# A change to a kernel

A Trainium2 kernel in raw Bass. Each change is traced through the code before it is run; then its result is given, and at the end why.

## The inputs

From the reference program:

~~~python
D_MODEL = 1024
BATCH = 1
SEQ = 512
DEPTH = 2
N_EVEN = (DEPTH + 1) // 2
N_ODD = DEPTH // 2
POOL_WINDOWS = (2, 4, 8, 16)
POOL_GROUPS = 4
POOL_WIDTH = D_MODEL // 2
POOL_GDIM = POOL_WIDTH // POOL_GROUPS
SGU_GROUPS = 4
SGU_WIDTH = D_MODEL // 2
SGU_GDIM = SGU_WIDTH // SGU_GROUPS
SGU_CHUNK = 128
EVEN_IN = POOL_WIDTH + 2 * SGU_WIDTH
EVEN_MIX = POOL_WIDTH + SGU_WIDTH
NSA_HEADS = 8
NSA_KV_GROUPS = 2
NSA_HPG = NSA_HEADS // NSA_KV_GROUPS
NSA_HEAD_DIM = 64
NSA_WIDTH = NSA_HEADS * NSA_HEAD_DIM
NSA_KV_WIDTH = NSA_KV_GROUPS * NSA_HEAD_DIM
CMP_BLOCK = 32
CMP_STRIDE = 16
CMP_HIDDEN = 128
SEL_BLOCK = 64
SEL_TOPK = 16
WINDOW = 512
Q_BLOCK = 128
FORCE_SCORE = 1.0e4
ROPE_THETA = 500000.0
ROPE_DIM = NSA_HEAD_DIM // 4
RET_HEADS = 4
RET_HEAD_DIM = 128
RET_WIDTH = RET_HEADS * RET_HEAD_DIM
RET_CHUNK = 128
RET_THETA = 10000.0
ODD_IN = NSA_WIDTH + 6 * NSA_KV_WIDTH + 3 * NSA_HEADS + 4 * RET_WIDTH
ODD_MIX = NSA_WIDTH + RET_WIDTH
NEG_INF = -1.0e30
SEG = 128
def setup_inputs(seed=0):
    out = dict(first_inputs(seed))
    for name, value in second_inputs(seed + 1).items():
        if name != "x":
            out[name + "_2"] = value
    return out
def setup_inputs(seed=0):
    import zlib
    import numpy as np
    out = dict(_drawn_inputs(seed))
    spreads = {}
    factors = {'ev_sgu_ln_b': 4.5,
     'od_cmp_k_pos': 8.0,
     'attn_norm_2': 3.878,
     'out_norm_dil_2': 5.611,
     'out_norm_fox_2': 5.974,
     'ffn_norm_2': 7.216,
     'b_router_group_2': 8.0,
     'b_router_expert_2': 8.0,
     'final_norm_2': 2.728}
    for name, (base, spread) in spreads.items():
        noise = np.random.default_rng([zlib.crc32(name.encode()), seed]).standard_normal(out[name].shape)
        drawn = base * np.exp(spread * noise) if base else spread * noise
        out[name] = __import__('jax').numpy.asarray(drawn.astype(out[name].dtype))
    for name, factor in factors.items():
        out[name] = (out[name] * factor).astype(out[name].dtype)
    return out
~~~

## The kernel

This version passes the check below. Parts that the changes do not touch are left out, as marked.

~~~python
import numpy as np
from contextlib import ExitStack
import concourse.bass as bass
from concourse import mybir
fp32 = mybir.dt.float32
fp32r = mybir.dt.float32r
bf16 = mybir.dt.bfloat16
i32 = mybir.dt.int32
ALU = mybir.AluOpType
ACT = mybir.ActivationFunctionType
AX = mybir.AxisListType
P = 128
D = 1024
T = 512
MT = T // P
KT = D // P
# ... lines 17 to 19 left out
OD = 3352
W2 = 3080
DH = 64
NH = 8
RH, RD = 4, 128
# ... lines 25 to 33 stand in the diff
RQ_, RK_, RV_, RG_ = 1304, 1816, 2328, 2840
QA_, KA_, VA_, QF_, KF_, VF_, FP_ = 0, 512, 1024, 1536, 2048, 2560, 3072
TW = 640
class Chain:
    def __init__(self, eng, sem, base=0):
        self.eng, self.sem, self.n = eng, sem, base
    def add(self, ins):
        ins.then_inc(self.sem, 1)
        self.n = self.n + 1
    def wait(self):
# ... lines 44 to 50 stand in the diff
        def sb(name, shape, dt=fp32):
            return ctx.enter_context(nc.sbuf_tensor(name, shape, dt))
        def sem(name):
            return ctx.enter_context(nc.semaphore(name))
        OPS_AT = -(-nc.sbuf_base // 32) * 32
        RING_AT = OPS_AT + 4 * 2 * KT * T
        sb("arena", [P, 2 * KT * T + 3 * WR])
        OPS = nc.alloc_sbuf_tensor_at("OPS", [P, 2 * KT, T], fp32, offset=OPS_AT)
        OPS_R = nc.alloc_sbuf_tensor_at("OPS_R", [P, 2 * KT, T], fp32r, offset=OPS_AT)
        RING = nc.alloc_sbuf_tensor_at("RING", [P, 3 * WR], fp32, offset=RING_AT)
        RING_R = nc.alloc_sbuf_tensor_at("RING_R", [P, 3 * WR], fp32r, offset=RING_AT)
        HT = OPS[:, 0:KT]
        HTH, HTL = OPS_R[:, 0:KT], OPS_R[:, KT:2 * KT]
        BIAS = OPS[:, KT:KT + NH]
        X = sb("X", [P, MT, D])
        Y = sb("Y", [P, MT, D])
        Z = sb("Z", [P, MT * OD])
        ST = sb("ST", [P, 2112])
        WK = sb("WK", [P, 3072])
        PR = WK[:, 0:1024].rearrange("p (s n) -> p s n", s=2)
        SBI = WK[:, 1024:2048].rearrange("p (s n) -> p s n", s=2)
        PTS = WK[:, 2048:3072].rearrange("p (s k n) -> p s k n", s=2, k=4)
        SIL = WK[:, 0:1536].rearrange("p (s n) -> p s n", s=3)
        RAW = WK[:, 2048:3072].rearrange("p (s n) -> p s n", s=2)
        GP = sb("GP", [P, 2, D])
        ident = sb("ident", [P, P])
# ... lines 77 to 79 left out
        causal_b = sb("causal_b", [P, P], bf16)
        cmask_b = sb("cmask_b", [P, MT, NC + 1], bf16)
        gains = sb("gains", [P, 7, KT])
# ... lines 83 to 89 stand in the diff
        ring_full = [sem(f"ring_full{i}") for i in range(3)]
        s_whi = sem("weights_high")
# ... lines 92 to 95 left out
        def ring_slot(n):
            return RING[:, (n % 3) * WR:(n % 3 + 1) * WR]
# ... lines 98 to 105 left out
        def split_chunk(eng, name, n, it=0):
            c, o = chunks[n], (n % 3) * WR
            raw, high = slice(o, o + c["words"]), slice(o + HW, o + HW + c["words"])
            if name == "act":
                eng.wait_ge(ring_full[n % 3], it * 32 + c["value"])
                nc.scalar.activation(RING_R[:, high], RING[:, raw], ACT.Copy).then_inc(s_whi, 1)
            else:
                eng.wait_ge(s_whi, it * 3 + c["splits"])
                nc.vector.tensor_tensor(RING_R[:, raw], RING[:, raw], RING_R[:, high].bitcast(fp32), ALU.subtract).then_inc(s_wlo, 1)
# ... lines 115 to 119 left out
        def wait_split(eng, n, it=0):
# ... lines 121 to 128 left out
        def load_chunk(eng, n):
# ... lines 130 to 132 left out
            for dst, src in chunks[n]["loads"]:
                eng.dma_start(dst, src).then_inc(ring_full[n % 3], 16)
# ... lines 135 to 143 left out
        class Norm:
# ... lines 145 to 157 left out
            def act(self, act):
                np_ = len(self.parts)
                def stats(m):
                    act.wait_ge(self.ready[0], self.ready[1](m))
                    for i, (c0, c1) in enumerate(self.parts):
# ... lines 163 to 166 left out
                        nc.scalar.activation(stat[:, 16 + 8 * i + m:17 + 8 * i + m], stat[:, 8 * i + m:8 * i + m + 1],
                                             ACT.Sqrt, bias=stat[:, 60:61], scale=1.0 / (c1 - c0)).then_inc(self.stats.sem, 1)
# ... lines 169 to 185 left out
            def place(self, t, u):
                m, hf = u // 2, u % 2
                return t[:, 4 * hf:4 * hf + 4, m * P:(m + 1) * P]
            def dve(self, dve):
                np_ = len(self.parts)
                for m in range(MT):
                    if self.normed:
                        self.reciprocals(dve, m)
                        for i, (c0, c1) in enumerate(self.parts):
# ... lines 195 to 201 stand in the diff
                self.evac(dve, MT - 1)
            def reciprocals(self, dve, m):
# ... lines 204 to 211 left out
            def evac(self, dve, m):
                for hf in range(2):
                    u = 2 * m + hf
                    dve.wait_ge(*self.tr.at(u + 1))
                    dst = RAW[:, hf, :].rearrange("p (a b) -> p a b", a=4) if self.split else self.place(HT, u)
# ... lines 217 to 220 left out
                    if self.gain is None:
                        nc.vector.tensor_copy(dst, src).then_inc(done, 1)
                    else:
                        g = gains[:, self.gain, 4 * hf:4 * hf + 4].unsqueeze(2).to_broadcast([P, 4, P])
                        nc.vector.tensor_tensor(dst, src, g, ALU.mult).then_inc(done, 1)
                for u in range(2 * m, 2 * m + 2 if self.split else 0):
                    dve.wait_ge(*self.hi.at(u + 1))
                    nc.vector.tensor_tensor(self.place(HTL, u), RAW[:, u % 2, :].rearrange("p (a b) -> p a b", a=4),
                                            self.place(HTH, u).bitcast(fp32), ALU.subtract).then_inc(self.ht.sem, 1)
# ... lines 230 to 245 left out
        class Proj:
            def __init__(self, name, norm, w, width, dst, fn):
# ... lines 248 to 252 left out
                for j, (c0, c1) in enumerate(self.cols):
                    wd = c1 - c0
# ... lines 255 to 268 left out
            def pe(self, pe):
                for j, (c0, c1) in enumerate(self.cols):
                    wd = c1 - c0
# ... lines 272 to 288 left out
            def wait_cols(self, eng, n):
                for e in ("act", "dve"):
                    eng.wait_ge(*self.out[e].at(sum(w[0] == e for w in self.who[:MT * n])))
# ... lines 292 to 312 left out
        class Down:
# ... lines 314 to 354 left out
            def split_hidden(self, eng, name, j):
# ... lines 356 to 361 left out
                else:
                    eng.wait_ge(*self.xhi.at(j + 1))
                    nc.vector.tensor_tensor(HTL[:, o:o + 2, :], z, HTH[:, o:o + 2, :].bitcast(fp32), ALU.subtract).then_inc(self.xlo.sem, 1)
# ... lines 365 to 371 left out
            def act(self, act):
# ... lines 373 to 375 left out
                for m in range(MT):
# ... lines 377 to 380 left out
                    nc.scalar.activation(stat[:, 16 + m:17 + m], stat[:, m:m + 1], ACT.Sqrt,
                                         bias=stat[:, 60:61], scale=1.0 / D).then_inc(self.st.sem, 1)
# ... lines 383 to 665 left out
        def angles_dve(dve):
# ... lines 667 to 679 left out
            c1 = 6.28125
# ... lines 681 to 851 left out
        class Attention:
# ... lines 853 to 869 left out
            def pe(self, pe):
                us, NU = self.units, self.NU
                def scores(it, u):
# ... lines 873 to 878 left out
                    if x["mask"] is not None:
                        mask, c0 = x["mask"]
                        nc_ = nc.tensor.matmul(PB[:, u % 2, c0:w], ident_b[:], mask, start=False, stop=True)
                    nc_.then_inc(self.qk, 1)
                def turned(it, u):
                    x = us[u]
                    pe.wait_ge(self.ex, it * NU + u + 1)
                    w = x["w"]
                    for b in range((w + P - 1) // P):
                        bw = min(P, w - b * P)
                        t = nc.tensor.transpose(PB[0:bw, 2 + u % 2, b * P:(b + 1) * P],
                                                PR[:, u % 2, b * P:b * P + bw], ident[:])
                    t.then_inc(self.tr, 1)
# ... lines 892 to 905 left out
                with pe.Fori(0, self.pairs) as it:
                    ns = len(self.staged)
                    pe.wait_ge(self.stg, it * self.n_pool + self.n_qk)
                    for k, (src, dst, scale) in enumerate(self.staged):
                        if k >= 2:
                            pe.wait_ge(self.te, it * ns + k - 1)
                        rows = src.shape[2]
# ... lines 913 to 947 left out
            def out_T(self, eng, it, u):
# ... lines 949 to 951 left out
                rows = min(w, P)
                n = (w + P - 1) // P
                src = PB[0:rows, 2 + u % 2, 0:n * P]
                dst = PTS[0:rows, u % 2, 0:n, :].rearrange("p a b -> p (a b)")
# ... lines 956 to 959 left out
            def dve(self, dve):
# ... lines 961 to 974 left out
                def add_out(it, u, cnt):
# ... lines 976 to 978 left out
                    def step(ins):
                        cnt[0] += 1
                        ins.then_inc(self.sc, 1)
                        dve.wait_ge(self.sc, it * ns_ + cnt[0])
# ... lines 983 to 1030 left out
        def nsa_pool(pool):
            pool.wait_ge(t_o, RH + 1)
            with pool.Fori(0, 4) as it:
                pool.wait_ge(nsa.tm, it * 2)
                for g in range(2):
                    nc.gpsimd.tensor_copy(stv(g, DH), Zo[:, :, bass.ds(it * DH + g * 4 * DH, DH)]).then_inc(nsa.stg, 1)
# ... lines 1037 to 1044 left out
        def nsa_keys_act(act):
            for k, dst in enumerate(ksT + kwT):
                act.wait_ge(k_mm, k + 1)
                nc.scalar.activation(dst, PB[0:DH, k, :], ACT.Copy).then_inc(k_ev, 1)
        n_y1 = Norm("y1", Y, (nsa.oe, lambda m: 2 + nsa.pairs * nsa.NU), [(0, D)], normed=False)
        d_od = Down("od_out", KT, a["od_w_out"][0], 2, lambda eng, k: eng.wait_ge(*n_y1.ready_tile(MT - 1)))
# ... lines 1051 to 1070 left out
        def forget_dve(dve):
# ... lines 1072 to 1075 left out
            ch.wait()
            ch.add(nc.vector.tensor_scalar(lt[:, 0], lf[:], -1.0, None, ALU.mult))
            ch.wait()
# ... lines 1079 to 1081 left out
            ch.wait()
# ... lines 1083 to 1110 left out
        def bias_dve(dve):
            dve.wait_ge(b_mm, 1)
            for k, (c0, c1) in enumerate(((0, 512), (512, TW))):
                nc.vector.tensor_tensor(brow[:, c0:c1], PB[0:NH, 6 + k, 0:c1 - c0], badd[:, c0:c1], ALU.add).then_inc(b_sb, 1)
# ... lines 1115 to 1119 left out
        def bias_turn_dve(dve):
            dve.wait_ge(*p_2.mm.at((MT + 1) * len(p_2.cols)))
            dve.wait_ge(b_ld, 32)
            for half in range(2):
                nc.vector.tensor_copy(BIAS[:, 4 * half:4 * half + 4, :], bias_raw[half][:, :, T - 1::-1]).then_inc(b_rev, 1)
        STG = sb("STG", [P, 12 * 264 - 2112])
# ... lines 1126 to 1147 left out
        def two_pool(pool):
# ... lines 1149 to 1156 left out
            with pool.Fori(0, 4) as it:
                def z(base, p):
                    return Z2[:, :, bass.ds(it * 2 * DH + (p * DH + base), DH)]
                for p in range(2):
                    h = lambda k: c8[:, k, :, bass.ds(it * 2 + p, 1)]
                    for k, src in enumerate((QA_, KA_, QF_, KF_)):
                        dst = st2(6 * p + k, DH + 2 if k in (2, 3) else DH)
                        nc.gpsimd.tensor_copy(dst[:, :, 0:DH], z(src, p)).then_inc(two.stg, 1)
# ... lines 1165 to 1172 left out
        n_y2 = Norm("y2", Y, (two.oe, lambda m: 2 + two.pairs * two.NU), [(0, 512), (512, D)], gain=5)
        d_2 = Down("out2", KT, a["w_out_2"][0], None, lambda eng, k: eng.wait_ge(*n_y2.ready_tile(MT - 1)))
        n6 = Norm("n6", X, d_2.ready(), [(0, D)], rows=GP[:, 0, :], split=False)
        o_ = [0]
        Zr = lambda words: (Z[:, o_[0]:o_[0] + words], o_.__setitem__(0, o_[0] + words))[0]
        wrt = Zr(KT * 36).rearrange("p (k n) -> p k n", k=KT)
# ... lines 1179 to 1185 stand in the diff
        sel, se_t = L(EG), L(EG)
        oh1, oh2 = L(EG), L(EG)
        v1, v2, w1_, w2_, pm = L(1), L(1), L(1), L(1), L(1)
        a1, a2, aa = L(NE), L(NE), L(NE)
        rank, t32 = L(NE), L(NE)
        cnt_ = Zr(NE)
        nblk = Zr(NE)
        bend, bst, t32b = Zr(NE), Zr(NE), Zr(NE)
# ... lines 1194 to 1207 stand in the diff
        q_ex = sem("router_exp")
        q_rk = sem("router_rank_mm")
        q_oh = sem("router_onehot")
        q_id = sem("router_index_mm")
        q_done = sem("router_done")
        s_h2 = sem("h2_rows_stored")
# ... lines 1214 to 1220 stand in the diff
                    t = nc.tensor.matmul(PB[:, 4, m * 36:(m + 1) * 36], HT[:, k, m * P:(m + 1) * P], wrt[:, k, :],
                                         start=(k == 0), stop=(k == KT - 1))
            t.then_inc(q_mm, 1)
            pe.wait_ge(q_done, 1)
            for m in range(MT):
                for j in range(m + 1):
                    t = nc.tensor.matmul(PB[:, 5, m * NE:(m + 1) * NE], strict if j == m else ones[:], aa[:, j, :],
                                         start=(j == 0), stop=(j == m))
            t.then_inc(q_rk, 1)
            for j in range(MT):
                t = nc.tensor.matmul(PB[:, 6, 0:NE], ones[:], aa[:, j, :], start=(j == 0), stop=(j == MT - 1))
# ... lines 1232 to 1238 stand in the diff
            nc.scalar.activation(g_t, g_t, ACT.Exp).then_inc(q_ex, 1)
            act.wait_ge(q_ch, ROUTER_V)
# ... lines 1241 to 1247 stand in the diff
                ch.wait() if ch.n else None
                ch.add(nc.vector.tensor_tensor(o, x, y, op))
            def ts(o, x, s1, s2, op0, op1=None):
                ch.wait()
                ch.add(nc.vector.tensor_scalar(o, x, s1, s2, op0, op1) if op1 is not None
                       else nc.vector.tensor_scalar(o, x, s1, None, op0))
            def red(o, x, op):
                ch.wait()
                ch.add(nc.vector.tensor_reduce(o, x, AX.X, op))
# ... lines 1257 to 1266 left out
            ch.wait()
# ... lines 1268 to 1287 left out
            ch.wait()
            nc.vector.tensor_tensor(aa, a1, a2, ALU.add).then_inc(q_done, 1)
            dve.wait_ge(q_ex, 2)
            ts(w1_, w2_, 1.0, None, ALU.add)
            ch.wait()
            ch.add(nc.vector.reciprocal(w1_, w1_))
            tt(w2_, w2_, w1_, ALU.mult)
            tt(w1_, w1_, g1, ALU.mult)
            tt(w2_, w2_, g1, ALU.mult)
            dve.wait_ge(q_rk, 2)
            ch.wait()
# ... lines 1299 to 1331 stand in the diff
                tt(pm, pm, sl, ALU.add)
                for m in range(MT):
                    if n >= 2:
# ... lines 1335 to 1366 stand in the diff
        m_si = sem("expert_silu")
        m_h = sem("expert_hidden")
        m_ht = sem("hidden_T_mm")
# ... lines 1370 to 1514 stand in the diff
        l_st = sem("last_std")
# ... lines 1516 to 1527 stand in the diff
                for k, r in enumerate((R1, R2)):
                    nc.gpsimd.indirect_dma_start(
                        r[:, m % 2, :], None, slot_dram[:, :],
                        bass.IndirectOffsetOnAxis(ap=si[:, k, m:m + 1], axis=0)).then_inc(l_g[m % 2], 16)
# ... lines 1532 to 1546 left out
        def last_act(act):
            for m in range(MT):
# ... lines 1549 to 1552 left out
                nc.scalar.activation(stat[:, 16 + m:17 + m], stat[:, m:m + 1], ACT.Sqrt, bias=stat[:, 60:61],
                                     scale=1.0 / D).then_inc(l_st, 1)
# ... lines 1555 to 1558 left out
        def _(sp):
            sp.dma_start(ident[:], a["c_ident"]).then_inc(s_const, 16)
            sp.dma_start(X[:], a["x"][0].rearrange("(m p) n -> p m n", p=P)).then_inc(s_x, 16)
            for n in range(3):
                load_chunk(sp, n)
            for n in range(3, len(chunks)):
                load_chunk(sp, n)
            moe_sync(sp)
            for m in range(MT):
                sp.wait_ge(l_y, m + 1)
                sp.dma_start(out_v[:, m, :], Y[:, m, :]).then_inc(s_out, 16)
            sp.wait_ge(s_out, 16 * MT)
# ... lines 1571 to 1577 stand in the diff
                                   a["attn_norm_2"][0])):
                pool.dma_start(gains[:, i, :], v.rearrange("(k p) -> p k", p=P), allow_slow_non_contiguous=True
# ... lines 1580 to 1585 left out
            for dst, src in ((poolA, a["c_poolA"]), (poolB, a["c_poolB"]),
# ... lines 1587 to 1592 left out
                pool.dma_start(dst, src, allow_slow_non_contiguous=True).then_inc(s_ev, 16)
            load_gain(pool, 0)
            load_gain(pool, 1)
            for dst, src in ((posi[:], a["positions"][0].rearrange("(m p) -> p m", p=P)),
# ... lines 1597 to 1601 left out
                pool.dma_start(dst, src, allow_slow_non_contiguous=True).then_inc(s_od, 16)
            for dst, src in ((bfr[:], a["b_forget_2"].to_broadcast([P, NH])), (rb[:], a["rel_bias_2"])):
                pool.dma_start(dst, src, allow_slow_non_contiguous=True).then_inc(s_2, 16)
# ... lines 1605 to 1608 left out
            pool.dma_start(gnr, a["od_ret_gn_g"].to_broadcast([P, 512])).then_inc(s_ret, 16)
# ... lines 1610 to 1614 left out
            for dst, src in ((ohot, a["c_onehot"]), (badd, a["c_badd"].to_broadcast([NH, TW]))):
                pool.dma_start(dst, src, allow_slow_non_contiguous=True).then_inc(s_2b, 16)
# ... lines 1617 to 1623 left out
            load_gain(pool, 5)
            pool.wait_ge(*n5.ready_tile(MT - 1))
# ... lines 1626 to 1639 stand in the diff
            moe_pool(pool)
            last_pool(pool)
# ... lines 1642 to 1747 left out
def shape_constants():
# ... lines 1749 to 1766 left out
    tq = np.arange(MT)[None, :] * P + p
# ... lines 1768 to 1770 left out
    cm[:, :, :NC] = np.where(np.arange(NC) * CS + CB - 1 <= tq[:, :, None], 0, -BIG)
    k["c_cmask"] = cm
    dist = np.arange(TW) - (P - 1)
    d = np.maximum(dist, 1).astype(f)
    large = 16 + (np.log(d / f(16)) / f(np.log(2048 / 16)) * f(16)).astype(np.int32)
    bucket = np.where(dist < 16, np.maximum(dist, 0), np.minimum(large, 31))
    ok = dist >= 0
# ... lines 1778 to 1790 stand in the diff
    from concourse.bass_utils import run_bass_kernel_spmd
    nc = bacc.Bacc("TRN2", target_bir_lowering=False, num_devices=1)
    arrays = {n: np.ascontiguousarray(v) for n, v in inputs.items()}
    arrays.update(shape_constants())
    aps = {n: nc.dram_tensor("in_" + n, v.shape, mybir.dt.from_np(v.dtype), kind="ExternalInput").ap()
           for n, v in arrays.items()}
    out = nc.dram_tensor("out_x", (1, T, D), fp32, kind="ExternalOutput").ap()
# ... lines 1798 to 1800 left out
~~~

## The check

Each version is built for the chip and then run in the instruction-level simulator with its race detector on. The run must end, and the outputs must be finite and agree with the reference within bounds. A version can fail by a data race, a semaphore race, a deadlock, NaN or inf, wrong values, a read of memory that it has not written, or a refusal by the build. The simulator fills memory that was never written with NaN and refuses most reads of bytes that still belong to an earlier tile.

## Change 1, to the kernel above

~~~diff
--- before.py
+++ after.py
@@ -25,9 +25,12 @@
 NC, CB, CS = 31, 32, 16
 NE, DE = 32, 256
 NG, EG = 4, 8
-NO = 2 * T // P - 1
+HB = 64
+NO = 16
 NB = NE + NO
-assert NB % 3 == 0
+NPAIR = NB // 2
+NSTEP = NPAIR
+SKIP = 8192.0
 WR = 4096
 BIG = 1.0e30
 QC, KC_, VC_, KS_, VS_, KW_, VW_, GT_ = 0, 512, 640, 768, 896, 1024, 1152, 1280
@@ -44,7 +47,7 @@
         self.eng.wait_ge(self.sem, self.n)
 def program(nc, a, out):
     h2_dram = nc.dram_tensor("h2_rows", [T, D], fp32).ap()
-    slot_dram = nc.dram_tensor("expert_rows", [NB * P, D], fp32).ap()
+    slot_dram = nc.dram_tensor("expert_rows", [NB * HB, D], fp32).ap()
     bias_dram = nc.dram_tensor("distance_bias", [NH, TW], fp32).ap()
     ctx = ExitStack()
     with ctx:
@@ -83,7 +86,6 @@
         stat = sb("stat", [P, 64])
         PB = ctx.enter_context(nc.psum_tensor("PB", [P, 8, 512], fp32))
         s_const = sem("const_loaded")
-        idle = sb("idle", [P, 2])
         s_gain_n1 = sem("first_gain_loaded")
         s_gains = sem("gains_loaded")
         s_x = sem("x_loaded")
@@ -195,7 +197,9 @@
                             if self.rows is not None:
                                 dve.wait_ge(*self.rec.at(m * np_ + i + 1))
                                 r = stat[:, 32 + 8 * i + m:33 + 8 * i + m]
-                                nc.vector.scalar_tensor_tensor(Y[:, m, c0:c1], self.src[:, m, c0:c1], r, self.rows,
+                                turned = lambda x: x.rearrange("q (p k) -> q p k", k=KT)
+                                nc.vector.scalar_tensor_tensor(Y[:, m, c0:c1].rearrange("q (k p) -> q p k", k=KT),
+                                                               turned(self.src[:, m, c0:c1]), r, turned(self.rows),
                                                                ALU.mult, ALU.mult).then_inc(self.xn.sem, 1)
                     if m >= 1:
                         self.evac(dve, m - 1)
@@ -1179,7 +1183,9 @@
         brt = Zr(36)
         strict = Zr(P)
         o_io = o_[0]
-        io128, io40, tokid, pri = Zr(P), Zr(NB), Zr(MT), Zr(EG)
+        io128, iopair, tokid, pri = Zr(P), Zr(NPAIR), Zr(MT), Zr(EG)
+        io64, pair128, io7, iob, pidx = Zr(NE), Zr(NPAIR), Zr(7), Zr(NO), Zr(1)
+        n_io = o_[0] - o_io
         lg = Zr(MT * 36).rearrange("p (m n) -> p m n", m=MT)
         L = lambda n: Zr(MT * n).rearrange("p (m n) -> p m n", m=MT)
         gm, g_oh, g_t, g1 = L(1), L(4), L(4), L(1)
@@ -1194,14 +1200,14 @@
         slot1, slot2 = L(1), L(1)
         blk_ = L(1)
         si = sb("slot_i", [P, 2, MT], i32)
-        idxf = Zr(NB)
-        idxi = sb("idx_i", [P, NB + 2], i32)
+        idxi = sb("idx_i", [P, NPAIR], i32)
+        idxv = Zr(NPAIR)
+        cnt7 = Zr(7 * NE).rearrange("p (e j) -> p e j", j=7)
         bex = Zr(NO * NE).rearrange("p (b e) -> p b e", e=NE)
         bexs = Zr(NO)
-        bexi = sb("block_expert", [P, NB], i32)
+        widx = sb("weight_rows", [P, NO], i32)
         ohp = Zr(2 * P).rearrange("p (s n) -> p s n", s=2)
-        ohb = Zr(2 * NB).rearrange("p (s n) -> p s n", s=2)
-        moe0 = o_[0]
+        ohb = Zr(2 * NPAIR).rearrange("p (s n) -> p s n", s=2)
         s_rc = sem("router_consts")
         q_mm = sem("router_logits_mm")
         q_ch = sem("router_chain")
@@ -1214,7 +1220,7 @@
         def bc(x, n):
             return x.to_broadcast([P, MT, n])
         def router_pe(pe):
-            pe.wait_ge(s_rc, 16 * 7)
+            pe.wait_ge(s_rc, 16 * 6)
             pe.wait_ge(*n6.ready_tile(MT - 1))
             for m in range(MT):
                 for k in range(KT):
@@ -1232,7 +1238,7 @@
             t.then_inc(q_rk, 1)
             for n in range(2 * MT):
                 pe.wait_ge(q_oh, 2 * (n + 1))
-                nc.tensor.matmul(PB[:, 7, 0:NB], ohp[:, n % 2, :], ohb[:, n % 2, :], start=(n == 0), stop=(n == 2 * MT - 1)
+                nc.tensor.matmul(PB[:, 7, 0:NPAIR], ohp[:, n % 2, :], ohb[:, n % 2, :], start=(n == 0), stop=(n == 2 * MT - 1)
                                  ).then_inc(q_id, 1)
         def router_act(act):
             act.wait_ge(q_ch, 3)
@@ -1241,7 +1247,7 @@
             nc.scalar.activation(w2_, w2_, ACT.Exp).then_inc(q_ex, 1)
         ROUTER_V = 31
         def router_dve(dve):
-            dve.wait_ge(s_rc, 16 * 7)
+            dve.wait_ge(s_rc, 16 * 6)
             dve.wait_ge(q_mm, 1)
             ch = Chain(dve, q_ch)
             def tt(o, x, y, op):
@@ -1299,33 +1305,28 @@
             ch.add(nc.vector.tensor_copy(cnt_, PB[:, 6, 0:NE]))
             ch.wait()
             ch.add(nc.vector.tensor_copy(rank, PB[:, 5, 0:MT * NE].rearrange("p (m n) -> p m n", m=MT)))
-            ts(nblk, cnt_, float(P), None, ALU.is_gt)
-            for j in range(2, MT):
-                ts(t32b, cnt_, float(j * P), None, ALU.is_gt)
-                tt(nblk, nblk, t32b, ALU.add)
+            tt(cnt7, cnt_.unsqueeze(2).to_broadcast([P, NE, 7]), io7.unsqueeze(1).to_broadcast([P, NE, 7]), ALU.is_gt)
+            red(nblk, cnt7, ALU.add)
             ts(t32b, nblk, 0.0, None, ALU.mult)
             ch.wait()
             ch.add(nc.vector.tensor_tensor_scan(bend, nblk, t32b, 0.0, ALU.add, ALU.add))
             tt(bst, bend, nblk, ALU.subtract)
-            tt(bex, bend.unsqueeze(1).to_broadcast([P, NO, NE]), io40[:, 0:NO].unsqueeze(2).to_broadcast([P, NO, NE]), ALU.is_le)
+            tt(bex, bend.unsqueeze(1).to_broadcast([P, NO, NE]), iob.unsqueeze(2).to_broadcast([P, NO, NE]), ALU.is_le)
             red(bexs, bex, ALU.add)
-            ts(bexs, bexs, float(NE - 1), None, ALU.min)
-            ch.wait()
-            ch.add(nc.vector.tensor_copy(bexi[:, NE:NB], bexs))
-            ch.add(nc.vector.tensor_copy(bexi[:, 0:NE], io40[:, 0:NE]))
-            ts(bst, bst, float(NE - 1), float(P), ALU.add, ALU.mult)
-            tt(bst, bst, io40x[:, 0:NE], ALU.subtract)
-            ts(t32, rank, float(P), None, ALU.is_ge)
+            ts(widx[:], bexs, float(P), pidx, ALU.mult, ALU.add)
+            ts(bst, bst, float(NE - 1), float(HB), ALU.add, ALU.mult)
+            tt(bst, bst, io64, ALU.subtract)
+            ts(t32, rank, float(HB), None, ALU.is_ge)
             tt(t32, t32, bst.unsqueeze(1).to_broadcast([P, MT, NE]), ALU.mult)
             tt(rank, rank, t32, ALU.add)
-            tt(rank, rank, io40x[:, 0:NE].unsqueeze(1).to_broadcast([P, MT, NE]), ALU.add)
+            tt(rank, rank, io64.unsqueeze(1).to_broadcast([P, MT, NE]), ALU.add)
             n = 0
             for k, (as_, sl) in enumerate(((a1, slot1), (a2, slot2))):
                 tt(t32, rank, as_, ALU.mult)
                 red(sl, t32, ALU.add)
                 ch.wait()
                 ch.add(nc.vector.tensor_copy(si[:, k, :], sl.rearrange("p m a -> p (m a)")))
-                tt(bex2, bc(sl, NB), io40x.unsqueeze(1).to_broadcast([P, MT, NB]), ALU.is_ge)
+                tt(bex2, bc(sl, NPAIR), pair128.unsqueeze(1).to_broadcast([P, MT, NPAIR]), ALU.is_ge)
                 red(blk_, bex2, ALU.add)
                 ts(blk_, blk_, 1.0, None, ALU.subtract)
                 ts(pm, blk_, -float(P), None, ALU.mult)
@@ -1335,32 +1336,34 @@
                         dve.wait_ge(q_id, n - 1)
                     ch.wait()
                     nc.vector.tensor_scalar(ohp[:, n % 2, :], io128, pm[:, m, :], None, ALU.is_equal).then_inc(q_oh, 1)
-                    nc.vector.tensor_scalar(ohb[:, n % 2, :], io40, blk_[:, m, :], tokid[:, m:m + 1], ALU.is_equal, ALU.mult
+                    nc.vector.tensor_scalar(ohb[:, n % 2, :], iopair, blk_[:, m, :], tokid[:, m:m + 1], ALU.is_equal, ALU.mult
                                             ).then_inc(q_oh, 1)
                     n += 1
             dve.wait_ge(q_id, 2 * MT)
-            ch.add(nc.vector.memset(idxi[:, NB:NB + 2], 0))
-            nc.vector.tensor_copy(idxi[:, 0:NB], PB[:, 7, 0:NB]).then_inc(q_done, 1)
+            ch.add(nc.vector.tensor_scalar(idxv, PB[:, 7, 0:NPAIR], 0.0, SKIP, ALU.is_equal, ALU.mult))
             ch.wait()
-            dve.wait_ge(q_done, 2)
-        bex2 = Zr(MT * NB).rearrange("p (m b) -> p m b", m=MT)
-        io40x = Zr(NB)
-        moe0 = o_[0]
-        Xg = Z[:, moe0:moe0 + 3 * D].rearrange("p (s n) -> p s n", s=3)
-        XgT = Y[:].rearrange("p m n -> p (m n)")[:, 0:3 * D].rearrange("p (s k n) -> p s k n", s=3, k=KT)
-        Ob = [ST[:, 0:D], ST[:, D:2 * D], Z[:, moe0 + 3 * D:moe0 + 4 * D]]
-        Hs, Hh, HhT = [WK[:, i * 768:(i + 1) * 768].rearrange("p (s n) -> p s n", s=3) for i in range(3)]
-        assert moe0 + 4 * D <= MT * OD, moe0
-        idc = sb("idx_col", [P, 3], i32)
-        ht_flat = HT.rearrange("p k n -> p (k n)")
-        bias_flat = BIAS.rearrange("p k n -> p (k n)")
-        EGU = [RING[:, 0:4096], RING[:, 4096:8192], ht_flat]
-        EDW = [RING[:, 8192:10240], RING[:, 10240:12288], bias_flat[:, 0:2048]]
+            nc.vector.scalar_tensor_tensor(idxi[:], PB[:, 7, 0:NPAIR], -1.0, idxv, ALU.add, ALU.add).then_inc(q_done, 1)
+        bex2 = Zr(MT * NPAIR).rearrange("p (m b) -> p m b", m=MT)
+        GU_WORDS, D_WORDS = 2 * 2 * KT * DE, 2 * 2 * D
+        arena_ops = OPS[:].rearrange("p k n -> p (k n)")
+        moe_gu = [RING[:, 0:GU_WORDS], arena_ops, Zr(GU_WORDS)]
+        moe_gu = [x.rearrange("p (b t k n) -> p b t k n", b=2, t=2, k=KT) for x in moe_gu]
+        moe_d = [RING[:, GU_WORDS:GU_WORDS + D_WORDS], Y[:].rearrange("p m n -> p (m n)")]
+        moe_d = [x.rearrange("p (b j n) -> p b j n", b=2, j=2) for x in moe_d]
+        Xg = Zr(2 * D).rearrange("p (s n) -> p s n", s=2)
+        assert o_[0] <= MT * OD, o_[0]
+        XgT = WK[:, 0:2 * D].rearrange("p (s k n) -> p s k n", s=2, k=KT)
+        Hs, Hh = [WK[:, 2 * D + i * 512:2 * D + (i + 1) * 512].rearrange("p (s n) -> p s n", s=2) for i in range(2)]
+        HhT = STG[:, 0:512].rearrange("p (s j n) -> p s j n", s=2, j=2)
+        Ob = [ST[:, 0:D], ST[:, D:2 * D]]
+        pair_of = [p for i in range(NPAIR // 3) for p in (2 * i, 2 * i + 1, NE // 2 + i)]
+        step_of = {p: s for s, p in enumerate(pair_of)}
+        def gu_buffer(s):
+            return 2 if s % 3 == 2 else pair_of[s] % 2
         m_w = [sem(f"expert_gate_up_w{s}") for s in range(3)]
-        m_wd = [sem(f"expert_down_w{s}") for s in range(3)]
-        m_idle = sem("idle_steps")
-        m_ix = sem("block_index")
-        m_g = [sem(f"rows_gathered{s}") for s in range(3)]
+        m_wd = [sem(f"expert_down_w{s}") for s in range(2)]
+        m_z = sem("rows_cleared")
+        m_g = [sem(f"rows_gathered{s}") for s in range(2)]
         m_t = sem("rows_T_mm")
         m_te = sem("rows_T")
         m_gu = sem("gate_up_mm")
@@ -1370,145 +1373,158 @@
         m_he = sem("hidden_T")
         m_d = sem("expert_down_mm")
         m_od = sem("rows_out")
-        m_st = [sem(f"rows_stored{s}") for s in range(3)]
-        LOOPS = NB // 3 - 1
+        m_st = [sem(f"rows_stored{s}") for s in range(2)]
+        w_rows = [a[w][0].rearrange("e (p k) n -> (e p) (k n)", p=P)
+                  for w in ("w_expert_gate_2", "w_expert_up_2", "w_expert_down_2")]
         def moe_sync(sp):
-            def load_gu(s, e):
-                gu = EGU[s].rearrange("p (k t n) -> p k t n", k=KT, t=2)
-                for t, w in enumerate(("w_expert_gate_2", "w_expert_up_2")):
-                    sp.dma_start(gu[:, :, t, :], a[w][0][e].rearrange("a (k p) n -> p (a k) n", p=P)).then_inc(m_w[s], 16)
-            def load_d(s, e):
-                sp.dma_start(EDW[s].rearrange("p (k n) -> p k n", k=2),
-                             a["w_expert_down_2"][0][e].rearrange("a (k p) n -> p (a k) n", p=P)).then_inc(m_wd[s], 16)
+            def load_gate_up(p):
+                for b in range(2):
+                    rows = slice((2 * p + b) * P, (2 * p + b + 1) * P)
+                    for t in range(2):
+                        sp.dma_start(moe_gu[p % 2][:, b, t].rearrange("p k n -> p (k n)"), w_rows[t][rows, :]
+                                     ).then_inc(m_w[p % 2], 16)
+            def load_down(p):
+                s = step_of[p]
+                for b in range(2):
+                    rows = slice((2 * p + b) * P, (2 * p + b + 1) * P)
+                    sp.dma_start(moe_d[s % 2][:, b].rearrange("p j n -> p (j n)"), w_rows[2][rows, :]
+                                 ).then_inc(m_wd[s % 2], 16)
             n = len(chunks)
             for c in range(n - 3, n):
                 s, v = chunks[c]["done"]
                 sp.wait_ge(s, v)
-            for s in range(3):
-                if s == 2:
-                    sp.wait_ge(q_mm, 1)
-                load_gu(s, slice(s, s + 1))
-                load_d(s, slice(s, s + 1))
-            sp.wait_ge(q_done, 2)
-            with sp.Fori(0, LOOPS) as it:
-                for s in range(3):
-                    e = sp.value_load(bexi[0:1, bass.ds(it * 3 + (3 + s), 1)], min_val=0, max_val=NE - 1)
-                    sp.wait_ge(m_gu, it * 3 + (s + 1))
-                    load_gu(s, bass.ds(e, 1))
-                    sp.wait_ge(m_d, it * 6 + (2 * s + 2))
-                    load_d(s, bass.ds(e, 1))
+            load_gate_up(0)
+            load_down(0)
+            sp.wait_ge(q_mm, 1)
+            load_gate_up(1)
+            sp.wait_ge(s_h2, 16 * MT)
+            load_down(1)
+            for i in range(1, NE // 4):
+                for p in (2 * i, 2 * i + 1):
+                    sp.wait_ge(m_gu, step_of[p - 2] + 1)
+                    load_gate_up(p)
+                for p in (2 * i, 2 * i + 1):
+                    sp.wait_ge(m_d, 2 * (step_of[p] - 1))
+                    load_down(p)
+        def moe_clear(pool):
+            nc.gpsimd.memset(Xg, 0.0).then_inc(m_z, 1)
         def moe_pool(pool):
+            pool.wait_ge(m_z, 1)
             pool.wait_ge(s_h2, 16 * MT)
-            pool.sem_inc(m_idle, 1)
-            with pool.Fori(0, NB // 3) as it:
-                for s in range(3):
-                    pool.wait_ge(m_ix, it * 3 + (s + 1))
-                    pool.wait_ge(m_idle, it * 3 + (s + 1))
-                    nc.gpsimd.tensor_tensor(idle[:, 0:1], idle[:, 1:2], idle[:, 1:2], ALU.mult).then_inc(m_idle, 1)
-                    nc.gpsimd.indirect_dma_start(
-                        Xg[:, s, :], None, h2_dram[:, :],
-                        bass.IndirectOffsetOnAxis(ap=idc[:, s:s + 1], axis=0)).then_inc(m_g[s], 16)
+            pool.wait_ge(q_done, 2)
+            for s in range(NSTEP):
+                if s >= 2:
+                    pool.wait_ge(m_t, 2 * (s - 1))
+                nc.gpsimd.indirect_dma_start(
+                    Xg[:, s % 2, :], None, h2_dram[:, :],
+                    bass.IndirectOffsetOnAxis(ap=idxi[:, pair_of[s]:pair_of[s] + 1], axis=0),
+                    bounds_check=T - 1, oob_is_err=False).then_inc(m_g[s % 2], 16)
+                if s % 3 == 1:
+                    i, so = s // 3, s + 1
+                    if i:
+                        pool.wait_ge(m_gu, so - 2)
+                    for b in range(2):
+                        for t in range(2):
+                            nc.gpsimd.indirect_dma_start(
+                                moe_gu[2][:, b, t].rearrange("p k n -> p (k n)"), None, w_rows[t],
+                                bass.IndirectOffsetOnAxis(ap=widx[:, 2 * i + b:2 * i + b + 1], axis=0),
+                                bounds_check=NE * P - 1, oob_is_err=False).then_inc(m_w[2], 16)
+                    pool.wait_ge(m_d, 2 * (so - 1))
+                    for b in range(2):
+                        nc.gpsimd.indirect_dma_start(
+                            moe_d[so % 2][:, b].rearrange("p j n -> p (j n)"), None, w_rows[2],
+                            bass.IndirectOffsetOnAxis(ap=widx[:, 2 * i + b:2 * i + b + 1], axis=0),
+                            bounds_check=NE * P - 1, oob_is_err=False).then_inc(m_wd[so % 2], 16)
         def moe_pe(pe):
-            def turn_rows(it, s):
-                if not (isinstance(it, int) and 3 * it + s == 0):
-                    pe.wait_ge(m_te, it * 6 + 2 * s)
-                pe.wait_ge(m_g[s % 3], it * 16 + 16 * (s // 3 + 1))
+            def turn_rows(s):
+                if s:
+                    pe.wait_ge(m_te, 2 * s)
+                pe.wait_ge(m_g[s % 2], 16 * (s // 2 + 1))
                 for hf in range(2):
                     for k in range(4):
                         t = nc.tensor.transpose(PB[:, hf, k * P:(k + 1) * P],
-                                                Xg[:, s % 3, (4 * hf + k) * P:(4 * hf + k + 1) * P], ident[:])
+                                                Xg[:, s % 2, (4 * hf + k) * P:(4 * hf + k + 1) * P], ident[:])
                     t.then_inc(m_t, 1)
-            def gate_up(it, s):
-                pe.wait_ge(m_te, it * 6 + (2 * s + 2))
-                pe.wait_ge(m_w[s % 3], it * 32 + 32 * (s // 3 + 1))
-                gu = EGU[s % 3].rearrange("p (k n) -> p k n", k=KT)
+            def gate_up(s):
+                g = gu_buffer(s)
+                pe.wait_ge(m_te, 2 * s + 2)
+                pe.wait_ge(m_w[g], 64 * (s // 3 + 1 if g == 2 else pair_of[s] // 2 + 1))
                 for k in range(KT):
-                    t = nc.tensor.matmul(PB[:, 2 + s % 3, :], XgT[:, s % 3, k, :], gu[:, k, :], start=(k == 0), stop=(k == KT - 1))
+                    for b in range(2):
+                        h = slice(b * HB, (b + 1) * HB)
+                        t = nc.tensor.matmul(PB[h, 2 + s % 2, :], XgT[:, s % 2, k, h], moe_gu[g][:, b, :, k, :],
+                                             start=(k == 0), stop=(k == KT - 1))
                 t.then_inc(m_gu, 1)
-            def turn_hidden(it, s):
-                pe.wait_ge(m_h, it * 3 + (s + 1))
+            def turn_hidden(s):
+                pe.wait_ge(m_h, s + 1)
                 for j in range(2):
-                    t = nc.tensor.transpose(PB[:, 5, j * P:(j + 1) * P], Hh[:, s, j * P:(j + 1) * P], ident[:])
+                    t = nc.tensor.transpose(PB[:, 4 + s % 2, j * P:(j + 1) * P], Hh[:, s % 2, j * P:(j + 1) * P], ident[:])
                 t.then_inc(m_ht, 1)
-            def down(it, s):
-                pe.wait_ge(m_he, it * 3 + (s + 1))
-                pe.wait_ge(m_wd[s], it * 16 + 16)
-                pe.wait_ge(m_od, it * 6 + (2 * s + 2))
-                wd = EDW[s].rearrange("p (k n) -> p k n", k=2)
+            def down(s):
+                pe.wait_ge(m_he, s + 1)
+                pe.wait_ge(m_wd[s % 2], 32 * (s // 2 + 1))
+                if s:
+                    pe.wait_ge(m_od, 2 * s)
                 for hf in range(2):
                     for j in range(2):
-                        t = nc.tensor.matmul(PB[:, 6 + hf, :], HhT[:, s, j * P:(j + 1) * P], wd[:, j, hf * 512:(hf + 1) * 512],
-                                             start=(j == 0), stop=(j == 1))
+                        for b in range(2):
+                            h = slice(b * HB, (b + 1) * HB)
+                            t = nc.tensor.matmul(PB[h, 6 + hf, :], HhT[:, s % 2, j, h],
+                                                 moe_d[s % 2][:, b, j, hf * 512:(hf + 1) * 512],
+                                                 start=(j == 0), stop=(j == 1))
                     t.then_inc(m_d, 1)
-            def step(it, s, turn=True, gu=True):
-                if turn:
-                    turn_rows(it, s + 2)
-                turn_hidden(it, s)
-                if gu:
-                    gate_up(it, s + 1)
-                down(it, s)
-            turn_rows(0, 0)
-            turn_rows(0, 1)
-            gate_up(0, 0)
-            with pe.Fori(0, LOOPS) as it:
-                for s in range(3):
-                    step(it, s)
-            for s in range(3):
-                step(LOOPS, s, turn=(s < 1), gu=(s < 2))
+            turn_rows(0)
+            turn_rows(1)
+            gate_up(0)
+            for s in range(NSTEP):
+                if s + 2 < NSTEP:
+                    turn_rows(s + 2)
+                turn_hidden(s)
+                if s + 1 < NSTEP:
+                    gate_up(s + 1)
+                down(s)
         def moe_act(act):
-            def silu(it, s):
-                act.wait_ge(m_gu, it * 3 + (s + 1))
-                nc.scalar.activation(Hs[:, s % 3, :], PB[:, 2 + s % 3, 0:256], ACT.Silu).then_inc(m_si, 1)
-            def store(it, s):
-                act.wait_ge(m_od, it * 6 + (2 * s + 4))
-                act.dma_start(slot_dram[bass.ds(it * (3 * P) + s * P, P), :], Ob[s]).then_inc(m_st[s], 16)
-            silu(0, 0)
-            with act.Fori(0, LOOPS) as it:
-                for s in range(3):
-                    silu(it, s + 1)
-                    store(it, s)
-            for s in range(3):
-                if s < 2:
-                    silu(LOOPS, s + 1)
-                store(LOOPS, s)
+            def silu(s):
+                act.wait_ge(m_gu, s + 1)
+                nc.scalar.activation(Hs[:, s % 2, :], PB[:, 2 + s % 2, 0:DE], ACT.Silu).then_inc(m_si, 1)
+            def store(s):
+                act.wait_ge(m_od, 2 * s + 2)
+                act.dma_start(slot_dram[pair_of[s] * P:(pair_of[s] + 1) * P, :], Ob[s % 2]).then_inc(m_st[s % 2], 16)
+            silu(0)
+            for s in range(NSTEP):
+                if s + 1 < NSTEP:
+                    silu(s + 1)
+                store(s)
         def moe_dve(dve):
-            dve.sem_inc(m_od, 2)
-            for s in range(3):
-                dve.sem_inc(m_st[s], 16)
-                nc.vector.tensor_copy(idc[:, s:s + 1], idxi[:, s:s + 1]).then_inc(m_ix, 1)
-            def rows_T(it, s, index=True):
+            def rows_T(s):
                 for hf in range(2):
-                    dve.wait_ge(m_t, it * 6 + (2 * s + hf + 1))
-                    nc.vector.tensor_copy(XgT[:, s % 3, 4 * hf:4 * hf + 4, :].rearrange("p k n -> p (k n)"), PB[:, hf, :]
+                    dve.wait_ge(m_t, 2 * s + hf + 1)
+                    nc.vector.tensor_copy(XgT[:, s % 2, 4 * hf:4 * hf + 4, :].rearrange("p k n -> p (k n)"), PB[:, hf, :]
                                           ).then_inc(m_te, 1)
-                if index:
-                    nc.vector.tensor_copy(idc[:, s % 3:s % 3 + 1], idxi[:, bass.ds(it * 3 + (s + 3), 1)]).then_inc(m_ix, 1)
-            def hidden_T(it, s):
-                dve.wait_ge(m_ht, it * 3 + (s + 1))
-                nc.vector.tensor_copy(HhT[:, s, :], PB[:, 5, 0:256]).then_inc(m_he, 1)
-            def hidden(it, s):
-                dve.wait_ge(m_si, it * 3 + (s + 1))
-                nc.vector.tensor_tensor(Hh[:, s % 3, :], PB[:, 2 + s % 3, 256:512], Hs[:, s % 3, :], ALU.mult).then_inc(m_h, 1)
-            def rows_out(it, s):
-                dve.wait_ge(m_st[s], it * 16 + 16)
+            def hidden_T(s):
+                dve.wait_ge(m_ht, s + 1)
+                nc.vector.tensor_copy(HhT[:, s % 2].rearrange("p j n -> p (j n)"), PB[:, 4 + s % 2, 0:DE]).then_inc(m_he, 1)
+            def hidden(s):
+                dve.wait_ge(m_si, s + 1)
+                f = lambda x: x.rearrange("q (p j) -> q p j", j=2)
+                nc.vector.tensor_tensor(Hh[:, s % 2, :].rearrange("q (j p) -> q p j", j=2), f(PB[:, 2 + s % 2, DE:2 * DE]),
+                                        f(Hs[:, s % 2, :]), ALU.mult).then_inc(m_h, 1)
+            def rows_out(s):
+                if s >= 2:
+                    dve.wait_ge(m_st[s % 2], 16 * (s // 2))
                 for hf in range(2):
-                    dve.wait_ge(m_d, it * 6 + (2 * s + hf + 1))
-                    nc.vector.tensor_copy(Ob[s][:, hf * 512:(hf + 1) * 512], PB[:, 6 + hf, :]).then_inc(m_od, 1)
-            def step(it, s, turn=True, gu=True, index=True):
-                if turn:
-                    rows_T(it, s + 2, index)
-                hidden_T(it, s)
-                if gu:
-                    hidden(it, s + 1)
-                rows_out(it, s)
-            rows_T(0, 0)
-            rows_T(0, 1)
-            hidden(0, 0)
-            with dve.Fori(0, LOOPS) as it:
-                for s in range(3):
-                    step(it, s)
-            for s in range(3):
-                step(LOOPS, s, turn=(s < 1), gu=(s < 2), index=False)
+                    dve.wait_ge(m_d, 2 * s + hf + 1)
+                    nc.vector.tensor_copy(Ob[s % 2][:, hf * 512:(hf + 1) * 512], PB[:, 6 + hf, :]).then_inc(m_od, 1)
+            rows_T(0)
+            rows_T(1)
+            hidden(0)
+            for s in range(NSTEP):
+                if s + 2 < NSTEP:
+                    rows_T(s + 2)
+                hidden_T(s)
+                if s + 1 < NSTEP:
+                    hidden(s + 1)
+                rows_out(s)
         l_g = [sem("token_rows0"), sem("token_rows1")]
         l_a = sem("last_add")
         l_sq = sem("last_square")
@@ -1516,12 +1532,12 @@
         l_r = sem("last_rstd")
         l_y = sem("last_y")
         s_out = sem("out_stored")
-        R1 = Z[:, moe0:moe0 + 2 * D].rearrange("p (s n) -> p s n", s=2)
-        R2 = Z[:, moe0 + 2 * D:moe0 + 4 * D].rearrange("p (s n) -> p s n", s=2)
+        R1 = RING[:, 0:2 * D].rearrange("p (s n) -> p s n", s=2)
+        R2 = RING[:, 2 * D:4 * D].rearrange("p (s n) -> p s n", s=2)
         def last_pool(pool):
-            for s in range(3):
-                pool.wait_ge(m_st[s], 16 + 16 * (NB // 3))
-            pool.wait_ge(m_gu, NB)
+            for s in range(2):
+                pool.wait_ge(m_st[s], 16 * (NSTEP // 2))
+            pool.wait_ge(m_gu, NSTEP)
             for m in range(MT):
                 if m >= 2:
                     pool.wait_ge(l_a, 2 * (m - 1))
@@ -1571,7 +1587,6 @@
         @block.gpsimd
         def _(pool):
             nc.gpsimd.memset(ones[:], 1.0).then_inc(s_init, 1)
-            nc.gpsimd.memset(idle[:], 0.0)
             nc.gpsimd.memset(stat[:, 60:61], 1e-6).then_inc(s_init, 1)
             nc.gpsimd.memset(stat[:, 61:62], 1e-5).then_inc(s_init, 1)
             for i, v in enumerate((a["ln_mix_pre"][0], a["ln_mix_pre"][1], a["ln_ffn_pre"][0], a["ln_ffn_pre"][1],
@@ -1626,14 +1641,14 @@
             load_bias(pool, 1)
             two_pool(pool)
             two.done(pool)
-            for dst, src in ((wrt[:, :, 0:4], a["w_router_group_2"][0].rearrange("(k p) n -> p k n", p=P)),
-                             (wrt[:, :, 4:36], a["w_router_expert_2"][0].rearrange("(k p) n -> p k n", p=P)),
+            for dst, src in ((wrt[:, :, 0:4], a["w_router_group_2"][0].rearrange("(p k) n -> p k n", p=P)),
+                             (wrt[:, :, 4:36], a["w_router_expert_2"][0].rearrange("(p k) n -> p k n", p=P)),
                              (brt[:, 0:4], a["b_router_group_2"].to_broadcast([P, 4])),
                              (brt[:, 4:36], a["b_router_expert_2"].to_broadcast([P, NE])),
                              (strict, a["c_strict"]),
-                             (Z[:, o_io:o_io + P + NB + MT + EG], a["c_iotas"]),
-                             (io40x, a["c_io40x"].to_broadcast([P, NB]))):
+                             (Z[:, o_io:o_io + n_io], a["c_iotas"])):
                 pool.dma_start(dst, src, allow_slow_non_contiguous=True).then_inc(s_rc, 16)
+            moe_clear(pool)
             for m in range(MT):
                 pool.wait_ge(*n6.xn.at(m + 1))
                 pool.dma_start(h2_dram[m * P:(m + 1) * P, :], Y[:, m, :]).then_inc(s_h2, 16)
@@ -1778,13 +1793,10 @@
     count = (dist <= 128) * 1 + (dist % 4 == 0) + (dist % 16 == 0)
     k["c_onehot"] = ((np.arange(32)[:, None] == bucket[None]) & ok & (count > 0)).astype(f)
     k["c_badd"] = np.where(ok & (count > 0), np.log(np.maximum(count, 1)), -BIG).astype(f)[None]
-    io = np.zeros((P, P + NB + MT + EG), f)
-    io[:, :P] = np.arange(P)
-    io[:, P:P + NB] = np.arange(NB)
-    io[:, P + NB:P + NB + MT] = tq
-    io[:, P + NB + MT:] = EG - np.arange(EG)
-    k["c_iotas"] = io
-    k["c_io40x"] = (np.arange(NB) * P).astype(f)[None]
+    each = lambda x: np.broadcast_to(np.asarray(x, f)[None], (P, len(x)))
+    k["c_iotas"] = np.concatenate([
+        each(np.arange(P)), each(np.arange(NPAIR)), tq + 1, each(EG - np.arange(EG)), each(np.arange(NE) * HB),
+        each(np.arange(NPAIR) * P), each((np.arange(7) + 1) * HB), each(np.arange(NO)), p], axis=1).astype(f)
     return k
 def kernel(**inputs):
     import concourse.bacc as bacc
~~~

### Trace

1. The diff, hunk by hunk:
   - Constants: HB=64, NO=16, NB=48, NPAIR=NSTEP=24, SKIP=8192.
   - `slot_dram` becomes [3072, 1024]; `idle` goes.
   - Norm with `rows`: Y is written with permuted columns.
   - Router constants and scratch: new iotas, `idxv`, `cnt7`, `widx`, a smaller `ohb`; `s_rc` target is 16*6.
   - Router DVE: block arithmetic in units of 64, and the `idxi` form. Bank 7 uses 24 columns.
   - Expert buffers: `moe_gu` (RING, OPS, Z), `moe_d` (RING, Y), Xg in Z, XgT/Hs/Hh in WK, HhT in STG, Ob in ST.
   - Expert loops on sync, pool, PE, ACT and DVE are unrolled to 24 steps. Banks are 0-1, 2-3, 4-5 and 6-7; semaphores are m_w, m_wd, m_z, m_g, m_st and others.
   - R1/R2 move to RING; final waits change; router weights are loaded "(p k)"; `moe_clear` is added; host iotas change.

2. Permutation. Y column k*128+p holds feature p*8+k. Transposing block k puts feature p*8+k on partition p. `wrt` is loaded "(p k) n -> p k n", and expert rows are "e (p k) n -> (e p) (k n)", so both agree. Hidden: Hh column j*128+p holds hidden p*2+j, and down rows are p*2+j. This is consistent for n6, whose single part is (0, D); constructor lines of other norms are left out.

3. Constants. The load list has six entries: two for wrt, two for brt, strict and iotas, so 16*6 is right. `n_io` = 128+24+4+8+32+24+7+16+1 = 244, and the host concatenation has the same widths in the same order. `tq + 1` marks token ids from 1, so 0 means empty.

4. Z space in words. wrt, brt and strict take 452; the iotas 244 (696); `lg` 144 (840); gm to g1 40 (880); sel to oh2 128 (1008); v1 to pm 20 (1028); a1, a2, aa 384 (1412); rank, t32 256 (1668); cnt_, nblk and the three bend arrays 160 (1828). Slots and blk_ add 12 (1840); idxv, cnt7, bex, bexs, ohp and ohb add 1080 (2920); bex2 adds 96 (3016). `moe_gu[2]` adds 8192 and Xg 2048, giving 13256 against MT*OD = 13408. It fits.

5. Index arithmetic. An empty slot gives -1 + 8192 = 8191, above T-1 = 511, so the gather skips it. A token gives id+1-1. Extra blocks: 1024 assignments with at most 512 per expert give at most 14 or so blocks beyond the first, under NO=16. `io7` covers 64 to 448. `widx` for an unused block is 32*128+p, above NE*P-1, and is skipped, leaving old bytes whose results no slot names. These close.

6. PSUM. Does `start=True` for b=1 clear b=0's group in the same bank? The halves are partitions 0-63 and 64-127. The Trainium skill's PSUM page says a first matmul clears bits only over the quadrants that it writes, and that groups in different quadrants of one bank are independent. Closed. Output starts 0 and 64 are legal column-tile starts.

7. Sizes. GU_WORDS = 2*2*8*256 = 8192: RING 0:8192 and the whole of OPS. D_WORDS = 4096: RING 8192:12288 and Y. OPS holds HT, and `load_gate_up(1)` follows `sp.wait_ge(q_mm, 1)`, after the router's matmuls read HT. Y is replaced after `sp.wait_ge(s_h2, 16 * MT)`. `moe_clear` writes Z 11208:13256 after `two.done(pool)`, whose body is left out.

8. Weight semaphores. `pair_of` is 0,1,16,2,3,17,4,5,18 and so on. `m_w[0]` and `m_w[1]` reach 64 per pair; for step 3, pair 2 waits for 128. `m_wd` mixes sync and pool loads on one semaphore: step 2's load waits `m_d >= 2*(2-1)` = 2, so step 0's down has already passed its wait for 32. Each later load follows the consumer two steps before. No semaphore race there.

9. First trips on pool. s=0: gather step 0, `m_g[0]` to 16. s=1: gather step 1, `m_g[1]` to 16. Then `if s % 3 == 1:` holds with i=0, so=2. The four gate/up gathers issue without a wait, since `if i:` is false. Next is `pool.wait_ge(m_d, 2 * (so - 1))`, that is m_d >= 2. Only after it come the two down gathers, and then s=2 with its `wait_ge(m_t, 2)` and the row gather for step 2.

10. First trips on PE. `turn_rows(0)`, `turn_rows(1)` and `gate_up(0)` need m_g[0] >= 16, m_g[1] >= 16, m_te >= 2 twice and m_w[0] >= 64; all can be met. The loop at s=0 begins with `if s + 2 < NSTEP: turn_rows(s + 2)`, so `turn_rows(2)`. It waits m_te >= 4, which DVE's `rows_T(1)` supplies, and then `pe.wait_ge(m_g[s % 2], 16 * (s // 2 + 1))` = m_g[0] >= 32. Then come `turn_hidden(0)`, `gate_up(1)` and only last `down(0)`.

11. Question: who can raise m_g[0] from 16 to 32? Only the pool's row gather for step 2, by `.then_inc(m_g[s % 2], 16)` with s=2. It lies behind the pool's wait for m_d >= 2. Who raises m_d? Only `t.then_inc(m_d, 1)` in `down`, twice per step, and the first call is `down(0)`. That lies behind the PE's wait for m_g[0] >= 32. Sync, ACT and DVE never increment m_d or m_g in the printed expert code; the old priming `dve.sem_inc` calls touched m_od and m_st, and they are gone. Pool waits for PE and PE waits for pool: a closed cycle.

12. Could data or timing break the cycle? All the waits are static, no branch depends on routing, and each engine meets its own waits in program order. With m_d at 0 and m_g[0] at 16 both stay for ever. DVE then stops in `rows_T(2)` on m_t >= 5. ACT finishes `silu(0)` and, if it gets there, stops in `silu(1)` on m_gu >= 2. Sync can finish loads 0 and 1 and then proceeds to m_gu >= 1, loads pair 2, and stops on m_gu >= 2 for pair 3.

13. Remaining places. Later overflow trips have the same shape: s=4 waits m_d >= 8 (down(3)), while PE's loop index 3 needs the gather for step 5 first. R1/R2 in RING follow `pool.wait_ge(m_gu, NSTEP)` and the store waits for all steps, so no read of RING's weights remains. `HhT` in STG is written by DVE before PE reads it, through m_he. XgT slot s%2 is refilled by `rows_T(s + 2)` after m_t of `turn_rows(s + 2)`, which PE issues behind `gate_up(s)`; that order holds. Ob slots wait on m_st.

14. Weighing. The router and layout parts close on the printed lines. The multi-dimensional moving operand `moe_gu[g][:, b, :, k, :]` carries 2 x 256 = 512 columns against a 512-column output, so the counts agree. The cycle at step 2 between `pool.wait_ge(m_d, 2)` and `pe.wait_ge(m_g[0], 32)` holds on every schedule and is met before any output is written. The forecast is a hang in the expert loop, with small room for an unseen line that a race check or the build would meet earlier.

Verdict before the run: it deadlocks (chance of passing: 3 in 100).

### Result

The version deadlocked.

~~~text
DeadlockException: Deadlock detected!
simulate(): machine quiescent with 38 timeline(s) still parked — deadlock:
  core 0 I-10066: parked on SemWait { wait: SyncWait { sync_type: semaphore, id: 228, ant_name: Some("rows_gathered0"), wait_mode: sem_ge_imm, wait_value: Some(32), wait_reg: None }, receive_overhead_ns: 29 }
  core 0 I-2187: parked on SemWait { wait: SyncWait { sync_type: semaphore, id: 232, ant_name: Some("gate_up_mm"), wait_mode: sem_ge_imm, wait_value: Some(2), wait_reg: None }, receive_overhead_ns: 8 }
  core 0 I-420: parked on SemWait { wait: SyncWait { sync_type: semaphore, id: 232, ant_name: Some("gate_up_mm"), wait_mode: sem_ge_imm, wait_value: Some(2), wait_reg: None }, receive_overhead_ns: 0 }
[cut]
~~~

## Trying a fix

Steps 9 to 11 found it: `rows_gathered0` >= 32 is `turn_rows(2)`; both `gate_up_mm` >= 2 waits follow from it. The weight block must run after its own step's row gather; moving it also mends step 13's later trips. The message is cut before the pool's wait.

~~~diff
--- before.py
+++ after.py
@@ -1420,6 +1420,6 @@
                     bass.IndirectOffsetOnAxis(ap=idxi[:, pair_of[s]:pair_of[s] + 1], axis=0),
                     bounds_check=T - 1, oob_is_err=False).then_inc(m_g[s % 2], 16)
-                if s % 3 == 1:
-                    i, so = s // 3, s + 1
+                if s % 3 == 2:
+                    i, so = s // 3, s
                     if i:
                         pool.wait_ge(m_gu, so - 2)
~~~

The block still runs eight times, for steps 2, 5 to 23, with the same `i` and counts. `down(so - 2)` now needs only row gathers already issued and weights that sync loads or an earlier trip gathered, so the pool's `m_d` wait can end. Buffer waits and semaphore order are unchanged. The remaining risk is a fault that the hang hid: a race in reused memory, the skipped gathers, or the new layout's values. Chance of passing: 80 in 100.

The patched version stopped with an error in the simulator.

~~~text
RuntimeError: Attempt to update semaphore #225 expert_down_w0 in software dma but it must start at 0 and instead its value is 32
~~~

### A second try, on top of the first

The first fault is gone: the pool now issues the step 2 row gather, passes `m_d` >= 2 and reaches the step 2 down gathers. A second fault shows, which the hang hid. The message says a software DMA must find its semaphore at 0 when it first updates it, and `expert_down_w0` holds 32. That is two loads of 16: sync's `load_down(0)` increments `m_wd[s % 2]` twice. The pool then uses `m_wd[so % 2]` with so=2, the same semaphore; `m_wd[1]` would fail likewise at so=5. The change set this off by indexing the semaphore by buffer although two kinds of DMA fill each buffer. Pool loads need their own semaphore. `gu_buffer(s)` already separates the producers, so `m_wd` follows it; each of three semaphores then serves one step in three, 32 per use.

~~~diff
--- before.py
+++ after.py
@@ -1362,5 +1362,5 @@
             return 2 if s % 3 == 2 else pair_of[s] % 2
         m_w = [sem(f"expert_gate_up_w{s}") for s in range(3)]
-        m_wd = [sem(f"expert_down_w{s}") for s in range(2)]
+        m_wd = [sem(f"expert_down_w{s}") for s in range(3)]
         m_z = sem("rows_cleared")
         m_g = [sem(f"rows_gathered{s}") for s in range(2)]
@@ -1389,5 +1389,5 @@
                     rows = slice((2 * p + b) * P, (2 * p + b + 1) * P)
                     sp.dma_start(moe_d[s % 2][:, b].rearrange("p j n -> p (j n)"), w_rows[2][rows, :]
-                                 ).then_inc(m_wd[s % 2], 16)
+                                 ).then_inc(m_wd[p % 2], 16)
             n = len(chunks)
             for c in range(n - 3, n):
@@ -1435,5 +1435,5 @@
                             moe_d[so % 2][:, b].rearrange("p j n -> p (j n)"), None, w_rows[2],
                             bass.IndirectOffsetOnAxis(ap=widx[:, 2 * i + b:2 * i + b + 1], axis=0),
-                            bounds_check=NE * P - 1, oob_is_err=False).then_inc(m_wd[so % 2], 16)
+                            bounds_check=NE * P - 1, oob_is_err=False).then_inc(m_wd[2], 16)
         def moe_pe(pe):
             def turn_rows(s):
@@ -1463,5 +1463,5 @@
             def down(s):
                 pe.wait_ge(m_he, s + 1)
-                pe.wait_ge(m_wd[s % 2], 32 * (s // 2 + 1))
+                pe.wait_ge(m_wd[gu_buffer(s)], 32 * (s // 3 + 1))
                 if s:
                     pe.wait_ge(m_od, 2 * s)
~~~

Sync alone now raises `m_wd[0]` and `m_wd[1]`, and the pool alone raises `m_wd[2]` from 0. Step s is use s // 3 of its semaphore, so 32 * (s // 3 + 1) counts exactly its loads. The next load on a semaphore follows a down product after the wait for the previous one. `m_w` and `m_g` never mix producers. One semaphore more stays below what the old kernel had here. A later value or memory fault remains possible. Chance of passing: 82 in 100.

The patched version passed the check.

The passing run confirms that both faults are gone: the row gather for step 2 now precedes the pool's `m_d` wait, and sync and pool loads no longer share an `m_wd` semaphore. It is a cure, though no run tested the second patch alone, and the patched version was not run on a chip. The overflow gate and up gathers for a step now stand behind that step's own row gather; for step 2 that puts them behind `wait_ge(m_t, 2)`.

## Why change 1 failed

The rule for the hang is from the code: each engine meets its waits in program order. In the kernel before the change, Pool never waited on `m_d`; sync loaded all expert weights. A chip would hang too, by the code (not run).

The second fault has its own rule. The Trainium skill's page "DMA: Bandwidth & Descriptors" asks for a dedicated semaphore that is 0 at its first DMA use. Before the change only sync's loads raised `m_wd`.

The trace in hindsight. Steps 9 to 11 decided the first run. Step 8 decided the second: it saw that `m_wd` mixes sync and pool loads and counted the waits rightly, but it asked only about a semaphore race, not about the value that Pool's first load finds there. Step 5 is loose in "at most 14 or so blocks beyond the first": e extra blocks over n experts need 64e + n assignments, so with 1024 the most is 15, still under NO=16. Step 13's later cycle is removed by the same hunk in the patched version. Step 7 rested partly on the left-out body of `two.done`. The pass supports the layout and router steps in the simulator only.

To carry over. When loads that wait on a late consumer are put on the queue that also issues a software pipeline's early gathers, run the first trips of both engines: a wait for trip 0's last result must not stand before a gather that trip 0 needs first. Give the loads of each issuing queue their own semaphore, even where they fill one buffer.
